# A change to a kernel

A Trainium2 kernel in raw Bass. Each change is traced through the code before it is run; then its result is given, and at the end why.

## The inputs

From the reference program:

~~~python
D_MODEL = 1024
BATCH = 1
SEQ = 2048
DEPTH = 1
GRID_W = 64
CTX_LEN = 256
M_HEADS = 4
M_HEAD_DIM = D_MODEL // M_HEADS
M_WIDTH = M_HEADS * M_HEAD_DIM
P_GROUPS = 4
P_WIDTH = D_MODEL // 2
P_GROUP_DIM = P_WIDTH // P_GROUPS
POOL_WINDOWS = (2, 4, 8, 16)
CHUNK = 128
N_DIR = 2
N_GATE_COLS = N_DIR * 2 * M_HEADS
N_BRANCH = 2
IN_SIZES = (M_WIDTH, M_WIDTH, M_WIDTH, M_WIDTH, M_WIDTH, N_GATE_COLS, P_WIDTH, P_WIDTH, N_BRANCH * D_MODEL)
IN_WIDTH = sum(IN_SIZES)
EPS = 1e-6
M_INIT = -1e30
kernel_name = 'hybrid_mlstm_pool_flow_block'
_drawn_inputs = setup_inputs
def setup_inputs(seed: int = 0) -> dict:
    key = jax.random.key(seed)
    ks = jax.random.split(key, 20)
    def nrm(k, shape, s):
        return jax.random.normal(k, shape, jnp.float32) * s
    i_b = nrm(ks[8], (DEPTH, N_DIR, 1, M_HEADS), 0.1)
    f_b = jnp.linspace(3.0, 6.0, M_HEADS, dtype=jnp.float32) + nrm(ks[9], (DEPTH, N_DIR, 1, M_HEADS), 0.1)
    return {
        'x': nrm(ks[0], (BATCH, SEQ, D_MODEL), 1.0),
        'c': nrm(ks[1], (BATCH, D_MODEL), 1.0),
        'ctx': nrm(ks[2], (BATCH, CTX_LEN, D_MODEL), 1.0),
        'c_ctx': nrm(ks[3], (D_MODEL,), 1.0),
        'norm_w': 1.0 + nrm(ks[4], (DEPTH, D_MODEL), 0.02),
        'ada_w': nrm(ks[5], (DEPTH, D_MODEL, 3 * D_MODEL), 0.5 * D_MODEL ** -0.5),
        'ada_b': nrm(ks[6], (DEPTH, 3 * D_MODEL), 0.01),
        'in_w': nrm(ks[7], (DEPTH, D_MODEL, IN_WIDTH), D_MODEL ** -0.5),
        'gate_b': jnp.concatenate([i_b, f_b], axis=2).reshape(DEPTH, N_GATE_COLS),
        'head_norm_w': 1.0 + nrm(ks[10], (DEPTH, M_WIDTH), 0.02),
        'pool_w': nrm(ks[11], (DEPTH, P_GROUPS, P_GROUP_DIM, P_GROUP_DIM), P_GROUP_DIM ** -0.5),
        'pool_scale': 1.0 + nrm(ks[12], (DEPTH, P_WIDTH), 0.1),
        'branch_m_w': nrm(ks[13], (DEPTH, M_WIDTH, D_MODEL), M_WIDTH ** -0.5),
        'branch_p_w': nrm(ks[14], (DEPTH, P_WIDTH, D_MODEL), P_WIDTH ** -0.5),
        'out_w': nrm(ks[15], (DEPTH, D_MODEL, D_MODEL), D_MODEL ** -0.5),
        'final_norm_w': 1.0 + nrm(ks[16], (D_MODEL,), 0.02),
    }
def setup_inputs(seed=0):
    import zlib
    import numpy as np
    out = dict(_drawn_inputs(seed))
    spreads = {}
    factors = {'ctx': 22.337,
     'c_ctx': 39.923,
     'norm_w': 8.0,
     'ada_b': 8.0,
     'head_norm_w': 64.0,
     'pool_scale': 5.643,
     'final_norm_w': 8.224}
    for name, (base, spread) in spreads.items():
        noise = np.random.default_rng([zlib.crc32(name.encode()), seed]).standard_normal(out[name].shape)
        drawn = base * np.exp(spread * noise) if base else spread * noise
        out[name] = __import__('jax').numpy.asarray(drawn.astype(out[name].dtype))
    for name, factor in factors.items():
        out[name] = (out[name] * factor).astype(out[name].dtype)
    return out
~~~

## The kernel

This version passes the check below. Parts that the changes do not touch are left out, as marked.

~~~python
import numpy as np
from contextlib import ExitStack
import concourse.bass as bass
from concourse import mybir
from concourse.alu_op_type import AluOpType as ALU
FP32 = mybir.dt.float32
FP32R = mybir.dt.float32r
ACT = mybir.ActivationFunctionType
P = 128
D = 1024
KT = D // P
SEQ, CTX = 2048, 256
TOK = CTX + SEQ
NX, NC = SEQ // P, CTX // P
NCH = NX + NC
GRID_W = 64
GRID_H = SEQ // GRID_W
HEADS = 4
# ... lines 19 to 25 left out
GATE0 = 5 * D
NGATE = 16
POOL0 = GATE0 + NGATE
ZP0 = POOL0 + PW
GM0 = ZP0 + PW
GP0 = GM0 + D
TQ = 512
NTQ = SEQ // TQ
VW = HD + 2
NQ = 5
def f32(ap):
    return ap.bitcast(FP32)
def hybrid_block(nc, x, c, ctx, c_ctx, norm_w, ada_w, ada_b, in_w, gate_b, head_norm_w, pool_w,
                 pool_scale, branch_m_w, branch_p_w, out_w, final_norm_w, out):
# ... lines 40 to 46 stand in the diff
    ends_d = scratch("ends_d", (2, 2, HEADS * NCH))
    mprev_d = scratch("mprev_d", (2, HEADS * NCH))
    negm_d = scratch("negm_d", (2, NCH, HEADS, P))
    cols_d = scratch("cols_d", (P, 2, NCH, NQ, HEADS))
    u_d = scratch("u_d", (KT, P, SEQ))
    gm_d = scratch("gm_d", (KT, P, SEQ))
    gp_d = scratch("gp_d", (KT, P, SEQ))
    xe_d = scratch("xe_d", (2, P, KT, SEQ // 2))
    p_d = scratch("p_d", (PG, P, SEQ))
    zp_d = scratch("zp_d", (PG, P, SEQ))
    mix_d = scratch("mix_d", (PG, P, SEQ))
    h_d = scratch("h_d", (NX, P, D))
    hsum_d = scratch("hsum_d", (NX, P, D))
    in_v = in_w[0].rearrange("(j p) n -> p j n", p=P)
    ada_v = ada_w[0].rearrange("(j p) n -> p j n", p=P)
    with ExitStack() as top:
        def sem(name):
            return top.enter_context(nc.semaphore(name))
        def keep(name, shape, dt=FP32):
            return top.enter_context(nc.sbuf_tensor(name, shape, dt))
        ident = keep("ident", [P, P])
        vcol = keep("vcol", [P, 64])
        mgate = keep("mgate", [P, KT])
        bank = [top.enter_context(nc.psum_tensor(f"bank{n}", [P, TQ], FP32)) for n in range(2)]
        upair = top.enter_context(nc.psum_tensor("bank2", [P, 2, TQ], FP32))
        bank += [upair[:, b, :] for b in range(2)]
        xypair = top.enter_context(nc.psum_tensor("bank4", [P, 2, TQ], FP32))
        bank += [xypair[:, b, :] for b in range(2)]
        bank += [top.enter_context(nc.psum_tensor(f"bank{n}", [P, TQ], FP32)) for n in range(6, 8)]
        HALF = SEQ // 2
        late = top.enter_context(ExitStack())
# ... lines 78 to 86 stand in the diff
                return xlate[part][:, k, t0 - CTX - HALF:t0 - CTX - HALF + w]
# ... lines 88 to 99 stand in the diff
        done_with = []
        with ExitStack() as ph:
            def sb(name, shape, dt=FP32):
                return ph.enter_context(nc.sbuf_tensor(name, shape, dt))
# ... lines 104 to 117 stand in the diff
            rt = sb("rt", [P, NCH])
            rstd = sb("rstd", [P, NCH])
            newton = sb("newton", [P, 3, NCH])
            wg = sb("wg", [P, KT, NGATE])
            th = sb("th", [P, 2 * KT])
            s1 = sb("s1", [P, 2 * KT])
            sc = sb("sc", [P, KT, 2])
            modA = sb("modA", [P, KT, 2])
            modB = sb("modB", [P, KT, 2])
            sc1 = sb("sc1", [P, KT, 2])
            v_loaded = sem1("v_loaded"); aw_loaded = [sem1(f"aw_loaded{n}") for n in range(WS1)]
            x_loaded = [sem1(f"x_loaded{n}") for n in range(XS)]
# ... lines 130 to 210 stand in the diff
                act.activation(th[:, :], vcol[:, VR["c"]:VR["c"] + 2 * KT], ACT.Tanh, scale=0.5).then_inc(c_tanh, 1)
                def squares(*tiles_):
                    for n in tiles_:
# ... lines 214 to 228 stand in the diff
                        act.wait_ge(x_turned, m + 1)
                        if g == 0 and j == 0:
# ... lines 231 to 245 stand in the diff
                dve.tensor_copy(vcol[:, 0:NV], bank[0][:, 0:NV]).then_inc(vcol_made, 1)
                dve.wait_ge(vcol_made, 1)
                dve.wait_ge(c_tanh, 1)
                dve.scalar_tensor_tensor(out=s1[:, :], in0=th[:, :], scalar=1.0,
                                         in1=vcol[:, VR["c"]:VR["c"] + 2 * KT], op0=ALU.add,
                                         op1=ALU.mult).then_inc(vcol_made, 1)
                dve.wait_ge(vcol_made, 2)
                dve.tensor_scalar(sc[:, :, :], s1[:, :].rearrange("p (a j) -> p j a", a=2), 0.5, None,
                                  ALU.mult).then_inc(c_ready, 1)
                def scales(g):
                    a, b = first[g], first[g + 1]
                    dve.wait_ge(squared, b)
                    dve.tensor_scalar(ms[:, a:b], ss[:, a:b], 1.0 / D, EPS, ALU.mult, ALU.add).then_inc(norm_dve, 1)
                    dve.wait_ge(rooted, g + 1)
                    dve.reciprocal(rstd[:, a:b], rt[:, a:b]).then_inc(norm_dve, 1)
                    for n, (dst, in0, in1) in enumerate(((newton[:, 0], rstd, ms), (newton[:, 1], newton[:, 0], rstd))):
                        dve.wait_ge(norm_dve, GSTEP * g + 2 + n)
                        dve.tensor_tensor(dst[:, a:b], in0[:, a:b], in1[:, a:b], ALU.mult).then_inc(norm_dve, 1)
                    dve.wait_ge(norm_dve, GSTEP * g + 4)
# ... lines 265 to 291 stand in the diff
                    last = dve.tensor_tensor(sc1[:, :, a], mod[:, KT:2 * KT, a],
                                             vcol[:, VR["ada"] + KT:VR["ada"] + 2 * KT], ALU.add)
                last.then_inc(mod_dve, 1)
                dve.wait_ge(mod_dve, 1)
                for a in range(2):
                    dve.scalar_tensor_tensor(out=modA[:, :, a], in0=sc1[:, :, a], scalar=1.0,
                                             in1=vcol[:, VR["norm"]:VR["norm"] + KT], op0=ALU.add,
# ... lines 299 to 306 stand in the diff
                        dve.tensor_copy(xn(0, j, t0, n), y[:, m % YS, 0:n]).then_inc(y_split, 1)
# ... lines 308 to 320 stand in the diff
                dve.tensor_scalar(vcol[:, VR["pool"]:VR["pool"] + PG], vcol[:, VR["pool"]:VR["pool"] + PG],
                                  0.5, None, ALU.mult)
                dve.tensor_scalar(vcol[:, VR["head"]:VR["head"] + KT], vcol[:, VR["head"]:VR["head"] + KT],
                                  0.25, None, ALU.mult)
        weights = top.enter_context(ExitStack())
        wraw = weights.enter_context(nc.sbuf_tensor("wraw", [P, 2, KT, P], FP32))
        wh = weights.enter_context(nc.sbuf_tensor("wh", [P, 2, KT, P], FP32R))
        wl = weights.enter_context(nc.sbuf_tensor("wl", [P, 2, KT, P], FP32R))
        wpair = wraw[:, :, :, :].rearrange("p a k f -> p (a k f)").rearrange("p (k f) -> p k f", k=KT)
        pair_loaded = sem("pair_loaded")
        HC = HEADS * NCH
        with ExitStack() as ph:
            def sb(name, shape, dt=FP32):
                return ph.enter_context(nc.sbuf_tensor(name, shape, dt))
            qks = sb("qks", [P, 2, 4, 2, P], FP32R)
            ymaj = sb("ymaj", [P, 2, TQ])
            kts = sb("kts", [P, 2, 4, P])
# ... lines 338 to 344 stand in the diff
            gt = [sb(f"gt{d}", [HC, P]) for d in range(2)]
            gm = [sb(f"gm{d}", [HC, P]) for d in range(2)]
            gq = [pz[0:HC, d * NQ * P:(d + 1) * NQ * P].rearrange("p (q t) -> p q t", q=NQ) for d in range(2)]
            zeros = sb("zeros", [HC, P])
            ce = [sb(f"ce{d}", [HEADS, 2, NCH]) for d in range(2)]
            cm = [sb(f"cm{d}", [HEADS, NCH]) for d in range(2)]
            mprev = [sb(f"mprev{d}", [HC, 1]) for d in range(2)]
            nmend = [sb(f"nmend{d}", [HC, 1]) for d in range(2)]
            colst = sb("colst", [P, NCH, NQ, HEADS])
            dexp = [sb(f"dexp{d}", [HC, 1]) for d in range(2)]
            R_LF, R_CUM, R_A, R_ENDS = 3, 5, 7, 9
            R_CARRY = R_ENDS + 6
            R_M = R_CARRY + 2
# ... lines 358 to 364 stand in the diff
            gpieces = [(0, CTX)] + [(CTX + TQ * n, TQ) for n in range(NTQ)]
            AT = {"decay": 1, "carry": 3, "weights": 5, "columns": 7}
            w_loaded = [sem(f"w_loaded{n}") for n in range(2)]
            w_hi = sem("w_hi"); w_lo = sem("w_lo")
# ... lines 369 to 379 left out
            PIECES = [(u, t, kind, t0, w) for u, (t, kind) in enumerate(UNITS)
# ... lines 381 to 397 left out
            def _(sp):
                def scan_pair():
                    sp.wait_ge(w_hi, HEADS * NU + 2)
                    sp.wait_ge(w_lo, HEADS * NU + 2)
                    sp.dma_start(wpair, in_v[:, :, O0:O0 + 2 * P]).then_inc(pair_loaded, 16)
# ... lines 403 to 410 left out
                def store_turned(i, m):
                    u, t, kind, t0, w = PIECES[m]
# ... lines 413 to 421 left out
                def body(i, ahead):
                    for m, (u, t, kind, t0, w) in enumerate(PIECES):
# ... lines 424 to 435 left out
                        if kind in "ps":
                            a = npz[m]
                            sp.wait_ge(piece_read, i * NPC + (m + 1 + 4))
                            sp.dma_start((p_d if kind == "p" else zp_d)[i, :, t0 - CTX:t0 - CTX + w],
# ... lines 440 to 448 left out
                    sp.wait_ge(kt_stored[n], 16 * HEADS * nk[-1] // 2)
                    sp.wait_ge(v_stored[n], 32 * HEADS * nv[-1] // 2)
            @block.gpsimd
            def _(pool):
# ... lines 453 to 462 stand in the diff
                pool.wait_ge(r_dve, R_ENDS)
                for d in range(2):
                    e = P - 1 if d == 0 else 0
                    pool.dma_start(ends_d[d, 0].rearrange("(a b) -> a b", b=1), gm[d][:, e:e + 1]).then_inc(ends_st, 16)
                    pool.dma_start(ends_d[d, 1].rearrange("(a b) -> a b", b=1), gb[d][:, e:e + 1]).then_inc(ends_st, 16)
# ... lines 468 to 477 left out
                for d in range(2):
                    for h in range(HEADS):
                        pool.dma_start(negm_d[d, :, h, :], gt[d][h * NCH:(h + 1) * NCH, :]).then_inc(negm_st, 16)
# ... lines 481 to 483 left out
                for part in range(2):
                    pool.dma_start(xe_d[part], f32(xearly[part][:, :, CTX:CTX + HALF])).then_inc(xe_stored, 16)
# ... lines 486 to 489 left out
            def _(pe):
                pe.sem_inc(piece_done, NPC)
                pe.sem_inc(turned, 2)
                def turn(i, m):
                    u, t, kind, t0, w = PIECES[m]
# ... lines 495 to 500 left out
                    for b in range(w // P):
                        mm = pe.transpose(bank[4 + r % 2][:, b * P:(b + 1) * P],
                                          ymaj[:, r % 2, b * P:(b + 1) * P], ident[:, :])
                    mm.then_inc(turned, 1)
                def turn_rows():
                    pe.wait_ge(r_act, 8)
                    for d in range(2):
                        for q in range(NQ):
                            mm = pe.transpose(bank[6 + d][:, q * HC:(q + 1) * HC], gq[d][:, q, :], ident[0:HC, 0:HC])
                        mm.then_inc(q_turned, 1)
                pe.wait_ge(g_lo, 1)
                for n, (t0, w) in enumerate(gpieces):
# ... lines 513 to 521 stand in the diff
                        if m == 0 or PIECES[m - 1][0] != u:
                            pe.wait_ge(w_hi, i * NU + (u + 1 + 2))
                            pe.wait_ge(w_lo, i * NU + (u + 1 + 2))
                        pe.wait_ge(piece_read, i * NPC + (m + 1))
                        for k in range(KT):
                            for n, (a, b) in enumerate(((wh, 0), (wh, 1), (wl, 0))):
                                mm = pe.matmul(bank[m % 4][:, 0:w], a[:, u % 2, k, :], xn(b, k, t0, w),
                                               start=(k == 0 and n == 0), stop=(k == KT - 1 and n == 2))
                        mm.then_inc(piece_done, 1)
# ... lines 531 to 536 left out
            def _(act):
                act.sem_inc(w_hi, 2)
                def turned_hi(i, m):
                    u, t, kind, t0, w = PIECES[m]
                    if kind == "v":
# ... lines 542 to 544 left out
                        act.activation(vs[:, a % 2, 0:cw, 0, :],
                                       bank[4 + r % 2][:, 0:w].rearrange("p (c t) -> p c t", t=P),
                                       ACT.Copy).then_inc(v_hi, 1)
                def split_hi(i, u):
                    if isinstance(i, int) and i == HEADS - 1 and u >= NU:
                        act.wait_ge(pair_loaded, 16)
                        act.wait_ge(piece_done, i * NPC + unit_end(u - 2))
                        act.activation(wh[:, u % 2], wpair[:, :, (u - NU) * P:(u - NU + 1) * P], ACT.Copy).then_inc(w_hi, 1)
                        return
                    act.wait_ge(w_loaded[u % 2], i * (16 * NU // 2) + 16 * (u // 2 + 1))
                    if u >= 2:
# ... lines 556 to 562 stand in the diff
                    for d in range(2):
                        act.activation(gm[d][:, :], gt[d][:, :], ACT.Exp, scale=-1.0).then_inc(r_act, 1)
                    act.wait_ge(r_act, 4)
                    for d in range(2):
                        act.activation(gb[d][:, :], gm[d][:, :], ACT.Ln, bias=1.0).then_inc(r_act, 1)
                def weights():
                    act.wait_ge(r_dve, R_QUANT)
                    for d in range(2):
                        act.activation(gq[d][:, 1, :], gm[d][:, :], ACT.Exp, bias=mprev[d][:, 0:1], scale=-1.0)
                        act.activation(gq[d][:, 2, :], gf[d][:, :], ACT.Exp, scale=-1.0)
                        act.activation(gq[d][:, 3, :], gi[d][:, :], ACT.Exp, bias=nmend[d][:, 0:1])
                        act.activation(gq[d][:, 4, :], zeros[:, :], ACT.Exp, bias=dexp[d][:, 0:1]).then_inc(r_act, 1)
                split_hi(0, 0)
# ... lines 576 to 584 stand in the diff
                        scale = HD ** -0.5 if kind == "k" else 1.0
                        if kind in "qk":
                            a, cw = nqk[m], w // P
                            act.wait_ge(piece_done, i * NPC + (NPC + m + 1))
                            if kind == "k":
                                act.wait_ge(turned, i * ntr[-1] + (ntr[m] + 1))
                                act.activation(ymaj[:, ntr[m] % 2, 0:w], bank[m % 4][:, 0:w], ACT.Copy,
                                               scale=scale).then_inc(y_copied, 1)
                            act.wait_ge(qk_stored[a % 2], i * (16 * nqk[-1] // 2) + 16 * (a // 2))
                            act.activation(qks[:, a % 2, 0:cw, 0, :],
                                           bank[m % 4][:, 0:w].rearrange("p (c t) -> p c t", t=P),
                                           ACT.Copy, scale=scale).then_inc(qk_hi, 1)
# ... lines 597 to 611 left out
            def _(dve):
# ... lines 613 to 615 left out
                def turned_lo(i, m):
                    u, t, kind, t0, w = PIECES[m]
                    r, cw = ntr[m], w // P
                    src = bank[4 + r % 2][:, 0:w].rearrange("p (c t) -> p c t", t=P)
                    if kind == "k":
# ... lines 621 to 623 left out
                        dve.tensor_copy(kts[:, a % 2, 0:cw], src).then_inc(turned_read, 1)
                    else:
                        a = nv[m]
                        dve.wait_ge(v_hi, i * nv[-1] + (a + 1))
                        dve.tensor_tensor(vs[:, a % 2, 0:cw, 1, :], src, f32(vs[:, a % 2, 0:cw, 0, :]),
                                          ALU.subtract).then_inc(turned_read, 1)
                def split_lo(i, u):
                    dve.wait_ge(w_hi, i * NU + (u + 1 + 2))
                    raw = wraw[:, u % 2]
                    if isinstance(i, int) and i == HEADS - 1 and u >= NU:
# ... lines 634 to 639 stand in the diff
                                                 op0=ALU.min, op1=ALU.subtract).then_inc(r_dve, 1)
                    dve.wait_ge(r_dve, R_LF)
                    fwd = [slice(None), slice(None, None, -1)]
                    for d in range(2):
                        s = fwd[d]
                        dve.tensor_tensor_scan(gb[d][:, s], zeros[:, :], gf[d][:, s], 0.0, ALU.add,
                                               ALU.add).then_inc(r_dve, 1)
                    dve.wait_ge(r_dve, R_CUM)
                    for d in range(2):
                        dve.tensor_tensor(gi[d][:, :], gi[d][:, :], gb[d][:, :], ALU.subtract).then_inc(r_dve, 1)
                    dve.wait_ge(r_dve, R_A)
                    for d in range(2):
                        s = fwd[d]
                        dve.tensor_tensor_scan(gm[d][:, s], zeros[:, :], gi[d][:, s], -3e38, ALU.add,
                                               ALU.max).then_inc(r_dve, 1)
                def carry():
                    dve.wait_ge(ends_ld, 32)
                    for d in range(2):
                        order = list(range(NCH)) if d == 0 else list(range(NC - 1, -1, -1)) + list(range(NCH - 1, NC - 1, -1))
                        dve.memset(cm[d][:, order[0]:order[0] + 1], M_INIT).then_inc(r_dve, 1)
                        if d == 0:
                            dve.wait_ge(r_dve, R_ENDS + 1)
                            dve.tensor_tensor_scan(cm[0][:, 1:NCH], ce[0][:, 0, 0:NCH - 1], ce[0][:, 1, 0:NCH - 1],
                                                   M_INIT, ALU.max, ALU.add).then_inc(r_dve, 1)
                        else:
                            dve.wait_ge(r_dve, R_ENDS + 3)
                            dve.tensor_tensor_scan(cm[1][:, 0:1], ce[1][:, 0, 1:2], ce[1][:, 1, 1:2],
                                                   M_INIT, ALU.max, ALU.add).then_inc(r_dve, 1)
                            dve.wait_ge(r_dve, R_ENDS + 4)
                            dve.tensor_tensor_scan(cm[1][:, NCH - 1:NCH], ce[1][:, 0, 0:1], ce[1][:, 1, 0:1],
                                                   cm[1][:, 0:1], ALU.max, ALU.add).then_inc(r_dve, 1)
                            dve.wait_ge(r_dve, R_ENDS + 5)
                            dve.tensor_tensor_scan(cm[1][:, NCH - 2:NC - 1:-1], ce[1][:, 0, NCH - 1:NC:-1],
                                                   ce[1][:, 1, NCH - 1:NC:-1], cm[1][:, NCH - 1:NCH],
                                                   ALU.max, ALU.add).then_inc(r_dve, 1)
                def exponents():
                    dve.wait_ge(mp_ld, 32)
                    for d in range(2):
                        dve.tensor_scalar(gm[d][:, :], gm[d][:, :], mprev[d][:, 0:1], None, ALU.max).then_inc(r_dve, 1)
                    dve.wait_ge(r_dve, R_M)
                    for d in range(2):
                        e = P - 1 if d == 0 else 0
                        dve.tensor_scalar(gt[d][:, :], gm[d][:, :], -1.0, None, ALU.mult).then_inc(r_dve, 1)
                        dve.tensor_scalar(nmend[d][:, :], gm[d][:, e:e + 1], -1.0, None, ALU.mult).then_inc(r_dve, 1)
                    for d in range(2):
                        dve.tensor_tensor(gf[d][:, :], gb[d][:, :], gm[d][:, :], ALU.add).then_inc(r_dve, 1)
                        dve.tensor_copy(gq[d][:, 0, :], gi[d][:, :]).then_inc(r_dve, 1)
                    dve.wait_ge(r_dve, R_NEGM + 4)
                    for d in range(2):
                        dve.tensor_scalar(gf[d][:, :], gf[d][:, :], -88.0, None, ALU.max).then_inc(r_dve, 1)
# ... lines 690 to 741 left out
        with ExitStack() as ph:
            def sb(name, shape, dt=FP32):
                return ph.enter_context(nc.sbuf_tensor(name, shape, dt))
            NCHAIN = 2 * HEADS
            CTX_STEPS = [(cc, h, d) for cc in range(NC) for h in range(HEADS) for d in range(2)]
            STEPS = [(n, h, d) for n in range(NX) for h in range(HEADS) for d in range(2)]
            NCS, NL = len(CTX_STEPS), len(STEPS)
            NHALF = NL // 2
            QS, KS, VS, SS = 4, 3, 4, 4
# ... lines 751 to 783 left out
            g_stored = [sem(f"g4_stored{n}") for n in range(2)]
# ... lines 785 to 801 left out
            XBANK, YBANK, SBANK = bank[4], bank[5], bank[6:8]
# ... lines 803 to 805 left out
            PIECES = [(trip, 2 * n + e, kind, e, tq) for trip in range(NTRIP)
# ... lines 807 to 846 left out
            def _(sp):
# ... lines 848 to 885 left out
                def store_piece(m):
                    trip, u, kind, e, tq = PIECES[m]
                    t0 = tokens(m)
# ... lines 889 to 896 left out
                def store_h(l):
                    n, h, d = STEPS[l]
                    sp.wait_ge(fin, 5 * (l + 1))
                    dst = h_d if l < NHALF else hsum_d
# ... lines 901 to 913 left out
                for t in range(LEAD):
                    for s in range(VS + CPS * (t - 1) if t else 0, min(VS + CPS * t, NCS)):
                        cc, h, d = CTX_STEPS[s]
# ... lines 917 to 960 left out
            def _(pe):
# ... lines 962 to 968 left out
                def score(l, n):
                    b, ka, qa = SCORES[n]
                    mm = pe.matmul(SBANK[l % 2][:, 0:P], k_t[:, l % KS, b, ka, :], q_t[:, l % QS, b, qa, :],
# ... lines 972 to 974 left out
                def update(s, L, V, ubank):
                    pe.wait_ge(ek_hi, s + 1)
                    pe.wait_ge(ek_lo, s + 1)
                    for b in range(HB):
                        for n, (e_, va) in enumerate(((ek_h, 0), (ek_h, 1), (ek_l, 0))):
                            mm = pe.matmul(ubank[:, b, 0:VW], e_[:, L, b * P:(b + 1) * P],
# ... lines 981 to 1002 left out
                def piece_matmul(x):
# ... lines 1004 to 1016 left out
                    mm = pe.matmul(bank[m % 2][:, :], a[:, u % 2, k, :], xlate[part][:, k, tq * TQ:(tq + 1) * TQ],
# ... lines 1018 to 1042 left out
            def _(act):
# ... lines 1044 to 1098 left out
                for t in range(NSLOT):
                    l = t - LEAD
                    if t < LEAD:
                        for s in range(CPS * t, CPS * t + CPS):
                            cc, h, d = CTX_STEPS[s]
# ... lines 1104 to 1134 left out
            def _(dve):
# ... lines 1136 to 1143 left out
                def context_update(s):
                    cc, h, d = CTX_STEPS[s]
# ... lines 1146 to 1219 left out
                for t in range(NSLOT):
                    l = t - LEAD
                    if t < LEAD:
                        for s in range(CPS * t, CPS * t + CPS):
                            cc, h, d = CTX_STEPS[s]
# ... lines 1225 to 1252 left out
            def _(pool):
# ... lines 1254 to 1280 left out
                def row_sums(src, dst, w):
                    step = 1
                    while step < w:
# ... lines 1284 to 1289 left out
                        src, dst, step = dst, src, 2 * step
                    return src, dst
                def col_sums(src, dst, w):
                    step, nr = 1, GRID_H // PARTS
                    while step < w:
# ... lines 1295 to 1300 left out
                        src, dst, step = dst, src, 2 * step
# ... lines 1302 to 1339 left out
        with ExitStack() as ph:
            def sb(name, shape, dt=FP32):
                return ph.enter_context(nc.sbuf_tensor(name, shape, dt))
# ... lines 1343 to 1397 left out
            ASIDE = bank[6]
# ... lines 1399 to 1417 left out
            def _(sp):
# ... lines 1419 to 1444 left out
                def gates(i, n, kind):
# ... lines 1446 to 1453 left out
                    src = gp_d if kind == "p" else gm_d
# ... lines 1455 to 1525 left out
            def _(pe):
                def turn_hidden(i, q):
# ... lines 1528 to 1531 left out
                    for j in range(KT):
                        mm = pe.transpose(bank[4 + j // 4][:, (j % 4) * P:(j % 4 + 1) * P],
                                          hsum[:, q, j * P:(j + 1) * P], ident[:, :])
                    mm.then_inc(h_turned, 1)
                def group(i, g):
# ... lines 1537 to 1543 left out
                    for n, (a, b) in enumerate(((pw_h, mix_h), (pw_h, mix_l), (pw_l, mix_h))):
                        mm = pe.matmul(bank[2 + g % 2][:, :], a[:, g, :], b[:, g % 2, :], start=(n == 0), stop=(n == 2))
                    mm.then_inc(mix_done, 1)
                def products(dst, w, b, col, kt, ready):
                    for k in range(kt):
                        ready(k)
                        for r, (a, c) in enumerate(((0, 0), (0, 1), (1, 0))):
                            mm = pe.matmul(dst[:, :], w[a][:, k, col:col + P], b[c][:, k, :],
# ... lines 1552 to 1581 left out
                def output_unit(i, n):
# ... lines 1583 to 1592 left out
                    def part(dst, k, q):
                        at = slice((Q + q) * P, (Q + q + 1) * P)
                        for r, (a, c) in enumerate(((m_h, 0), (m_h, 1), (m_l, 0))):
                            mm = pe.matmul(dst[:, q * W:(q + 1) * W].rearrange("p (a f) -> p a f", a=2), a[:, k, at],
                                           w[c][:, :, k, :], start=(k == 0 and r == 0), stop=(k == KT - 1 and r == 2))
                        return mm
                    if n == 0:
                        for k in range(KT):
# ... lines 1601 to 1603 left out
                            mm = part(ASIDE, k, 1)
# ... lines 1605 to 1607 left out
                    for q in range(2):
                        for k in range(KT):
                            mm = part(ASIDE if last and q else bank[n % 2], k, q)
# ... lines 1611 to 1643 left out
                def squares(i, q):
                    t = i * QT + q
                    act.wait_ge(h_loaded[q], 16 * (i + 1))
                    for h in range(HEADS):
                        if t or h:
                            act.wait_ge(h_act, t * HACT + h)
                        act.activation(junk_h[:, :], hsum[:, q, h * HD:(h + 1) * HD], ACT.Square,
                                       accum_out=hss[:, 0, q % 2, h:h + 1]).then_inc(h_act, 1)
                    act.wait_ge(h_dve, t * HSTEP + 1)
                    act.activation(hss[:, 2, q % 2], hss[:, 1, q % 2], ACT.Sqrt).then_inc(h_act, 1)
# ... lines 1654 to 1976 left out
~~~

## The check

Each version is built for the chip and then run in the instruction-level simulator with its race detector on. The run must end, and the outputs must be finite and agree with the reference within bounds. A version can fail by a data race, a semaphore race, a deadlock, NaN or inf, wrong values, a read of memory that it has not written, or a refusal by the build. The simulator fills memory that was never written with NaN and refuses most reads of bytes that still belong to an earlier tile.

## Change 1, to the kernel above

~~~diff
--- before.py
+++ after.py
@@ -40,7 +40,7 @@
     x, ctx, out = x[0], ctx[0], out[0]
     def scratch(name, shape):
         return nc.dram_tensor(name, shape, FP32, kind="Internal").ap()
-    gates_d = scratch("gates_d", (NGATE, TOK))
+    gates_d = scratch("gates_d", (2 * NGATE, TOK))
     qk_d = scratch("qk_d", (HEADS, 2, HB, P, NCH, 2, P))
     vk_d = scratch("vk_d", (NCH, HEADS, P, 3, HD))
     s_d = scratch("s_d", (HEADS, NX, P, P))
@@ -78,9 +78,8 @@
         early = top.enter_context(ExitStack())
         xlate = [late.enter_context(nc.sbuf_tensor(f"xlate{n}", [P, KT, HALF], FP32R, side="right")) for n in range(2)]
         xearly = [early.enter_context(nc.sbuf_tensor(f"xearly{n}", [P, KT, CTX + HALF], FP32R, side="right")) for n in range(2)]
-        wgh = early.enter_context(nc.sbuf_tensor("wgh", [P, KT, NGATE], FP32R, side="right"))
-        wgl = early.enter_context(nc.sbuf_tensor("wgl", [P, KT, NGATE], FP32R, side="right"))
-        gbias = early.enter_context(nc.sbuf_tensor("gbias", [NGATE, 1], FP32, side="right"))
+        wgs = early.enter_context(nc.sbuf_tensor("wgs", [P, KT, 2 * NGATE], FP32R, side="right"))
+        gbias = early.enter_context(nc.sbuf_tensor("gbias", [2 * NGATE, 1], FP32, side="right"))
         g_loaded = sem("g_loaded"); g_hi = sem("g_hi"); g_lo = sem("g_lo")
         def xn(part, k, t0, w):
             if t0 >= CTX + HALF:
@@ -88,12 +87,9 @@
             return xearly[part][:, k, t0:t0 + w]
         VR = {"norm": 0, "ada": 8, "head": 32, "pool": 40, "c": 44, "cc": 52}
         NV = 60
-        AS = 128
-        NAS, TS = 3 * D // AS, AS // P
-        NEARLY = 2 * NAS // 3
+        NF, NEARLY = 3 * KT, 2 * KT
         def later(g):
-            n = NEARLY + 2 * (g - 1)
-            return range(n, n + 2) if g >= 1 else ()
+            return range(NEARLY + 2 * (g - 1), NEARLY + 2 * g) if g >= 1 else ()
         groups = [(CTX // P, 0, 1, ctx)] + [(TQ // P, CTX + TQ * n, 0, x) for n in range(NTQ)]
         tiles = [(g, r) for g, (w, *_) in enumerate(groups) for r in range(w)]
         first = [sum(w for w, *_ in groups[:g]) for g in range(len(groups) + 1)]
@@ -104,14 +100,12 @@
             def sem1(name):
                 done_with.append(nc.alloc_semaphore(name))
                 return done_with[-1]
-            XS, YS, GS = 9, 2, 8
-            WS1 = 3
+            XS, YS, WS1 = 10, 2, 3
+            NSC, QT1 = 3, TQ // P
             vrow = sb("vrow", [NV, P])
-            aw = sb("aw", [P, WS1, KT, AS])
+            aw = sb("aw", [P, WS1, KT, P])
             xt = sb("xt", [P, XS, D])
-            junk = sb("junk1", [P, D], mybir.dt.bfloat16)
-            mrow = sb("mrow", [2, 2, AS])
-            diag = sb("diag", [P, GS, P])
+            diag = sb("diag", [P, 2 * QT1, P])
             y = sb("y", [P, YS, TQ])
             ss = sb("ss", [P, NCH])
             ms = sb("ms", [P, NCH])
@@ -130,81 +124,87 @@
             ident_made = sem1("ident_made"); v_turned = sem1("v_turned"); vcol_made = sem1("vcol_made")
             c_tanh = sem1("c_tanh"); c_ready = sem1("c_ready"); aw_used = sem1("aw_used")
             mod_dve = sem1("mod_dve"); squared = sem1("squared"); rooted = sem1("rooted")
-            norm_dve = sem1("norm_dve"); diag_made = sem1("diag_made"); row_made = sem1("row_made")
-            row_turned = sem1("row_turned"); x_turned = sem1("x_turned")
-            y_made = sem1("y_made"); y_split = sem1("y_split")
+            norm_dve = sem1("norm_dve"); x_scaled = sem1("x_scaled"); diag_made = sem1("diag_made"); x_turned = sem1("x_turned")
+            y_made = sem1("y_made"); y_split = sem1("y_split"); gz = sem1("gz")
             GSTEP = 6
+            XBANKS = [bank[n] for n in (0, 2, 3, 6)]
+            mod, mod_gate = (b[:, 0:4 * KT].rearrange("p (f a) -> p f a", a=2) for b in (bank[1], bank[7]))
             block = ph.enter_context(nc.Block())
             @block.sync
             def _(sp):
-                for key, src in (("norm", norm_w[0]), ("ada", ada_b[0]), ("head", head_norm_w[0]),
-                                 ("pool", pool_scale[0]), ("c", c[0]), ("cc", c_ctx)):
+                def weights_in(f):
+                    if f >= WS1:
+                        sp.wait_ge(aw_used, f - WS1 + 1)
+                    sp.dma_start(aw[:, f % WS1], ada_v[:, :, f * P:(f + 1) * P]).then_inc(aw_loaded[f % WS1], 16)
+                def rows_in(n):
+                    g, r = tiles[n]
+                    if n >= XS:
+                        sp.wait_ge(x_turned, KT * (tiles[n - XS][0] + 1))
+                    t0 = r * P + (0 if g == 0 else groups[g][1] - CTX)
+                    sp.dma_start(xt[:, n % XS, :], groups[g][3][t0:t0 + P, :]).then_inc(x_loaded[n % XS], 16)
+                for key, src in (("c", c[0]), ("cc", c_ctx), ("norm", norm_w[0]), ("ada", ada_b[0]),
+                                 ("head", head_norm_w[0]), ("pool", pool_scale[0])):
                     rows = src.shape[0] // P
                     sp.dma_start(vrow[VR[key]:VR[key] + rows, :],
                                  src.rearrange("(a b) -> a b", b=P)).then_inc(v_loaded, 16)
-                for n in range(NAS):
-                    if n == NEARLY:
-                        sp.dma_start(wg[:, :, :], in_v[:, :, GATE0:GATE0 + NGATE]).then_inc(g_loaded, 16)
-                        sp.dma_start(gbias[:, :], gate_b[0].rearrange("(a b) -> a b", b=1)).then_inc(g_loaded, 16)
-                    if n >= WS1:
-                        sp.wait_ge(aw_used, n - WS1 + 1)
-                    sp.dma_start(aw[:, n % WS1], ada_v[:, :, n * AS:(n + 1) * AS]).then_inc(aw_loaded[n % WS1], 16)
+                for f in range(NEARLY):
+                    weights_in(f)
+                    if 4 <= f < 4 + XS:
+                        rows_in(f - 4)
+                sp.wait_ge(gz, 1)
+                sp.dma_start(gbias[0:NGATE, :], gate_b[0].rearrange("(a b) -> a b", b=1)).then_inc(g_loaded, 16)
+                sp.dma_start(wg[:, :, :], in_v[:, :, GATE0:GATE0 + NGATE]).then_inc(g_loaded, 16)
+                for g in range(1, len(groups)):
+                    for n in range(XS, NCH):
+                        if tiles[n - XS][0] == g - 1:
+                            rows_in(n)
+                    for f in later(g):
+                        weights_in(f)
             @block.gpsimd
             def _(pool):
                 nc.gpsimd.memset(ident[:, :], 0.0).then_inc(ident_made, 1)
                 pool.wait_ge(ident_made, 1)
                 nc.gpsimd.affine_select(out=ident[:, :], in_=ident[:, :], compare_op=ALU.not_equal, fill=1.0,
                                         base=0, pattern=[[-1, P]], channel_multiplier=1).then_inc(ident_made, 1)
-                for n, (g, r) in enumerate(tiles):
-                    if 2 <= n < XS:
-                        pool.wait_ge(aw_used, n - 1)
-                    if n >= XS:
-                        back = tiles[n - XS][0]
-                        pool.wait_ge(x_turned, KT * (back + 1))
-                    src = groups[g][3]
-                    row = (n - first[g]) * P + (0 if g == 0 else groups[g][1] - CTX)
-                    pool.dma_start(xt[:, n % XS, :], src[row:row + P, :]).then_inc(x_loaded[n % XS], 16)
+                pool.memset(gbias[:, :], 0.0).then_inc(gz, 1)
+                for n in range(first[NSC]):
+                    pool.wait_ge(norm_dve, GSTEP * (tiles[n][0] + 1))
+                    pool.tensor_scalar(xt[:, n % XS, :], xt[:, n % XS, :], rstd[:, n:n + 1], None, ALU.mult).then_inc(x_scaled, 1)
             @block.tensor
             def _(pe):
                 pe.wait_ge(ident_made, 2)
                 pe.wait_ge(v_loaded, 16 * 6)
                 pe.transpose(bank[0][:, 0:NV], vrow[:, :], ident[0:NV, 0:NV]).then_inc(v_turned, 1)
                 pe.wait_ge(c_ready, 1)
-                def modulation(n):
-                    pe.wait_ge(aw_loaded[n % WS1], 16 * (n // WS1 + 1))
-                    if n >= 2:
-                        pe.wait_ge(row_made, n - 1)
+                def modulation(f):
+                    pe.wait_ge(aw_loaded[f % WS1], 16 * (f // WS1 + 1))
+                    dst = mod[:, f] if f < NEARLY else mod_gate[:, f - NEARLY]
                     for k in range(KT):
-                        mm = pe.matmul(bank[6 + n % 2][0:2, 0:AS], sc[:, k, :], aw[:, n % WS1, k, :],
-                                       start=(k == 0), stop=(k == KT - 1))
+                        mm = pe.matmul(dst, aw[:, f % WS1, k, :], sc[:, k, :], start=(k == 0), stop=(k == KT - 1))
                     mm.then_inc(aw_used, 1)
-                def turn_row(n):
-                    pe.wait_ge(row_made, n + 1)
-                    for t in range(TS):
-                        f = n * TS + t
-                        mm = pe.transpose(bank[1][:, 2 * f:2 * f + 2], mrow[:, n % 2, t * P:(t + 1) * P], ident[0:2, 0:2])
-                    mm.then_inc(row_turned, 1)
-                for n in range(NEARLY):
-                    modulation(n)
-                    if n >= 1:
-                        turn_row(n - 1)
-                turn_row(NEARLY - 1)
+                for f in range(NEARLY):
+                    modulation(f)
                 for g, (w, t0, kind, _) in enumerate(groups):
                     for j in range(KT):
                         m = KT * g + j
-                        pe.wait_ge(diag_made, first[g + 1])
-                        if m >= 2:
-                            pe.wait_ge(y_made, m - 1)
+                        if j == 0:
+                            if g < NSC:
+                                pe.wait_ge(x_scaled, first[g + 1])
+                            else:
+                                pe.wait_ge(diag_made, QT1 * (g - NSC + 1))
+                        if m >= 4:
+                            pe.wait_ge(y_made, m - 3)
                         for r in range(w):
                             n = first[g] + r
-                            mm = pe.matmul(bank[2 + m % 2][:, r * P:(r + 1) * P], xt[:, n % XS, j * P:(j + 1) * P],
-                                           diag[:, n % GS, :], start=True, stop=True)
+                            dst, src = XBANKS[m % 4][:, r * P:(r + 1) * P], xt[:, n % XS, j * P:(j + 1) * P]
+                            if g < NSC:
+                                mm = pe.transpose(dst, src, ident[:, :])
+                            else:
+                                mm = pe.matmul(dst, src, diag[:, n - first[NSC], :], start=True, stop=True)
                         mm.then_inc(x_turned, 1)
-                        for r, n in enumerate(later(g)):
+                        for r, f in enumerate(later(g)):
                             if j == 2 * r + 3:
-                                modulation(n)
-                            if j == 2 * r + 5:
-                                turn_row(n)
+                                modulation(f)
             @block.scalar
             def _(act):
                 act.wait_ge(vcol_made, 1)
@@ -214,15 +214,17 @@
                         act.wait_ge(x_loaded[n % XS], 16 * (n // XS + 1))
                         if n >= 1:
                             act.wait_ge(squared, n)
-                        act.activation(junk[:, :], xt[:, n % XS, :], ACT.Square,
+                        act.activation(xypair[:, :, :], xt[:, n % XS, :].rearrange("p (a t) -> p a t", a=2), ACT.Square,
                                        accum_out=ss[:, n:n + 1]).then_inc(squared, 1)
                 def root(g):
                     act.wait_ge(norm_dve, GSTEP * g + 1)
                     a, b = first[g], first[g + 1]
                     act.activation(rt[:, a:b], ms[:, a:b], ACT.Sqrt).then_inc(rooted, 1)
-                for g in range(2):
+                for g in range(NSC):
                     squares(*range(first[g], first[g + 1]))
                     root(g)
+                act.wait_ge(g_loaded, 32)
+                act.activation(wgs[:, :, 0:NGATE], wg[:, :, :], ACT.Copy).then_inc(g_hi, 1)
                 for g, (w, t0, kind, _) in enumerate(groups):
                     for j in range(KT):
                         m = KT * g + j
@@ -231,15 +233,13 @@
                             act.wait_ge(mod_dve, 3)
                         if m >= YS:
                             act.wait_ge(y_split, 2 * (m - YS + 1))
-                        act.activation(y[:, m % YS, 0:w * P], bank[2 + m % 2][:, 0:w * P], ACT.Identity,
+                        act.activation(y[:, m % YS, 0:w * P], XBANKS[m % 4][:, 0:w * P], ACT.Identity,
                                        bias=modB[:, j, kind:kind + 1], scale=modA[:, j, kind:kind + 1]).then_inc(y_made, 1)
-                        if g >= 1 and g + 1 < len(groups):
-                            if j < TQ // P:
-                                squares(first[g + 1] + j)
-                            elif j == TQ // P:
+                        if NSC - 1 <= g and g + 1 < len(groups):
+                            if 2 <= j < 2 + QT1:
+                                squares(first[g + 1] + j - 2)
+                            elif j == 2 + QT1:
                                 root(g + 1)
-                act.wait_ge(g_loaded, 32)
-                act.activation(wgh[:, :, :], wg[:, :, :], ACT.Copy).then_inc(g_hi, 1)
             @block.vector
             def _(dve):
                 dve.wait_ge(v_turned, 1)
@@ -265,27 +265,11 @@
                     dve.tensor_scalar(newton[:, 2, a:b], newton[:, 1, a:b], -0.5, 1.5, ALU.mult, ALU.add).then_inc(norm_dve, 1)
                     dve.wait_ge(norm_dve, GSTEP * g + 5)
                     dve.tensor_tensor(rstd[:, a:b], rstd[:, a:b], newton[:, 2, a:b], ALU.mult).then_inc(norm_dve, 1)
-                    dve.wait_ge(norm_dve, GSTEP * g + 6)
-                    if g >= 2:
-                        dve.wait_ge(x_turned, KT * (g - 1))
-                    for n in range(a, b):
-                        dve.tensor_scalar(diag[:, n % GS, :], ident[:, :], rstd[:, n:n + 1], None,
-                                          ALU.mult).then_inc(diag_made, 1)
-                def copy_row(n):
-                    dve.wait_ge(aw_used, n + 1)
-                    if n >= 2:
-                        dve.wait_ge(row_turned, n - 1)
-                    dve.tensor_copy(mrow[:, n % 2, :], bank[6 + n % 2][0:2, 0:AS]).then_inc(row_made, 1)
-                copy_row(0)
-                copy_row(1)
-                scales(0)
-                for n in range(2, 10):
-                    copy_row(n)
-                scales(1)
-                for n in range(10, NEARLY):
-                    copy_row(n)
-                dve.wait_ge(row_turned, NEARLY)
-                mod = bank[1][:, 0:6 * KT].rearrange("p (f a) -> p f a", a=2)
+                for g in range(NSC):
+                    scales(g)
+                dve.wait_ge(g_hi, 1)
+                dve.tensor_tensor(wgs[:, :, NGATE:2 * NGATE], wg[:, :, :], f32(wgs[:, :, 0:NGATE]), ALU.subtract).then_inc(g_lo, 1)
+                dve.wait_ge(aw_used, NEARLY)
                 for a in range(2):
                     dve.tensor_tensor(modB[:, :, a], mod[:, 0:KT, a], vcol[:, VR["ada"]:VR["ada"] + KT],
                                       ALU.add)
@@ -299,8 +283,6 @@
                                              op1=ALU.mult).then_inc(mod_dve, 1)
                 for g, (w, t0, kind, _) in enumerate(groups):
                     for j in range(KT):
-                        if g >= 1 and g + 1 < len(groups) and j == TQ // P + 1:
-                            scales(g + 1)
                         m = KT * g + j
                         dve.wait_ge(y_made, m + 1)
                         n = w * P
@@ -308,13 +290,14 @@
                         dve.wait_ge(y_split, 2 * m + 1)
                         dve.tensor_tensor(xn(1, j, t0, n), y[:, m % YS, 0:n], f32(xn(0, j, t0, n)),
                                           ALU.subtract).then_inc(y_split, 1)
-                        for r, n in enumerate(later(g)):
-                            if j == 2 * r + 3:
-                                copy_row(n)
-                dve.wait_ge(g_hi, 1)
-                dve.tensor_tensor(wgl[:, :, :], wg[:, :, :], f32(wgh[:, :, :]), ALU.subtract).then_inc(g_lo, 1)
-                dve.wait_ge(row_turned, NAS)
-                dve.tensor_tensor(mgate[:, :], mod[:, 2 * KT:3 * KT, 0],
+                        if NSC - 1 <= g and g + 1 < len(groups) and j == 2 + QT1:
+                            scales(g + 1)
+                            dve.wait_ge(norm_dve, GSTEP * (g + 2))
+                            for n in range(first[g + 1], first[g + 2]):
+                                dve.tensor_scalar(diag[:, n - first[NSC], :], ident[:, :], rstd[:, n:n + 1], None,
+                                                  ALU.mult).then_inc(diag_made, 1)
+                dve.wait_ge(aw_used, NF)
+                dve.tensor_tensor(mgate[:, :], mod_gate[:, 0:KT, 0],
                                   vcol[:, VR["ada"] + 2 * KT:VR["ada"] + 3 * KT], ALU.add).then_inc(mod_dve, 1)
                 dve.wait_ge(mod_dve, 4)
                 dve.tensor_scalar(mgate[:, :], mgate[:, :], 0.5, None, ALU.mult).then_inc(mod_dve, 1)
@@ -338,7 +321,7 @@
             vs = sb("vs", [P, 2, 4, 2, P], FP32R)
             pz = sb("pz", [P, 3 * TQ])
             pzs, tz = pz[:, 0:2 * TQ].rearrange("p (a t) -> p a t", a=2), pz[:, 2 * TQ:3 * TQ]
-            grow = pz[0:NGATE, 0:TQ]
+            grow = pz[0:2 * NGATE, :].rearrange("p (a t) -> p a t", a=3)
             gi = [sb(f"gi{d}", [HC, P]) for d in range(2)]
             gf = [sb(f"gf{d}", [HC, P]) for d in range(2)]
             gb = [sb(f"gb{d}", [HC, P]) for d in range(2)]
@@ -358,7 +341,7 @@
             R_NEGM = R_M + 4
             R_QUANT = R_NEGM + 8
             g_done = sem("g_done")
-            g_row = sem("g_row"); g_stored = sem("g_stored"); g_back = sem("g_back"); r_act = sem("r_act")
+            g_row = sem("g_row"); g_stored = sem("g_stored"); g_back = sem("g_back"); g_sum = sem("g_sum"); r_act = sem("r_act")
             r_dve = sem("r_dve"); ends_st = sem("ends_st"); ends_ld = sem("ends_ld"); mp_st = sem("mp_st")
             mp_ld = sem("mp_ld"); negm_st = sem("negm_st"); q_turned = sem("q_turned"); q_cols = sem("q_cols")
             cols_st = sem("cols_st")
@@ -453,10 +436,10 @@
                 nc.clear_and_free_semaphores(done_with)
                 for n, (t0, w) in enumerate(gpieces):
                     pool.wait_ge(g_row, n + 1)
-                    pool.dma_start(gates_d[:, t0:t0 + w], grow[:, 0:w]).then_inc(g_stored, 16)
+                    pool.dma_start(gates_d[:, t0:t0 + w], grow[:, n % 3, 0:w]).then_inc(g_stored, 16)
                 pool.wait_ge(g_stored, 16 * len(gpieces))
                 for d in range(2):
-                    for k, dst in ((0, gi[d]), (1, gf[d])):
+                    for k, dst in ((0, gi[d]), (1, gf[d]), (NGATE // HEADS, gm[d]), (NGATE // HEADS + 1, gb[d])):
                         r = 2 * HEADS * d + HEADS * k
                         pool.dma_start(dst[:, :], gates_d[r:r + HEADS, :].rearrange("h (c t) -> (h c) t", t=P))\
                             .then_inc(g_back, 16)
@@ -513,9 +496,10 @@
                     if n >= 2:
                         pe.wait_ge(g_row, n - 1)
                     for k in range(KT):
-                        for n3, (a, b) in enumerate(((wgh, 0), (wgh, 1), (wgl, 0))):
-                            mm = pe.matmul(bank[6 + n % 2][0:NGATE, 0:w], a[:, k, :], xn(b, k, t0, w),
-                                           start=(k == 0 and n3 == 0), stop=(k == KT - 1 and n3 == 2))
+                        pe.matmul(bank[6 + n % 2][0:2 * NGATE, 0:w], wgs[:, k, :], xn(0, k, t0, w),
+                                  start=(k == 0), stop=False)
+                        mm = pe.matmul(bank[6 + n % 2][0:NGATE, 0:w], wgs[:, k, 0:NGATE], xn(1, k, t0, w),
+                                       start=False, stop=(k == KT - 1))
                     mm.then_inc(g_done, 1)
                 def body(i, ahead):
                     for m, (u, t, kind, t0, w) in enumerate(PIECES):
@@ -556,7 +540,7 @@
                         act.wait_ge(piece_done, i * NPC + unit_end(u - 2))
                     act.activation(wh[:, u % 2], wraw[:, u % 2], ACT.Copy).then_inc(w_hi, 1)
                 def decay_logs():
-                    act.wait_ge(g_back, 64)
+                    act.wait_ge(g_sum, 4)
                     for d in range(2):
                         act.activation(gt[d][:, :], gf[d][:, :], ACT.Abs).then_inc(r_act, 1)
                     act.wait_ge(r_act, 2)
@@ -576,9 +560,9 @@
                 split_hi(0, 1)
                 for n, (t0, w) in enumerate(gpieces):
                     act.wait_ge(g_done, n + 1)
-                    if n >= 1:
-                        act.wait_ge(g_stored, 16 * n)
-                    act.activation(grow[:, 0:w], bank[6 + n % 2][0:NGATE, 0:w], ACT.Identity,
+                    if n >= 3:
+                        act.wait_ge(g_stored, 16 * (n - 2))
+                    act.activation(grow[:, n % 3, 0:w], bank[6 + n % 2][0:2 * NGATE, 0:w], ACT.Identity,
                                    bias=gbias[:, 0:1]).then_inc(g_row, 1)
                 def body(i, ahead):
                     for m, (u, t, kind, t0, w) in enumerate(PIECES):
@@ -634,6 +618,10 @@
                         raw = wpair[:, :, (u - NU) * P:(u - NU + 1) * P]
                     dve.tensor_tensor(wl[:, u % 2], raw, f32(wh[:, u % 2]), ALU.subtract).then_inc(w_lo, 1)
                 def decays():
+                    dve.wait_ge(g_back, 128)
+                    for d in range(2):
+                        dve.tensor_tensor(gi[d][:, :], gi[d][:, :], gm[d][:, :], ALU.add).then_inc(g_sum, 1)
+                        dve.tensor_tensor(gf[d][:, :], gf[d][:, :], gb[d][:, :], ALU.add).then_inc(g_sum, 1)
                     dve.wait_ge(r_act, 6)
                     for d in range(2):
                         dve.scalar_tensor_tensor(out=gf[d][:, :], in0=gf[d][:, :], scalar=0.0, in1=gb[d][:, :],
~~~

### Trace

1. Hunks in order.
   - `gates_d` grows to 32 rows. `wgs` replaces `wgh`/`wgl`, and `gbias` becomes 32 rows.
   - `NF`, `NEARLY` and `later` are redefined. `XS` becomes 10, `NSC` is 3, `junk`/`mrow` go, and `diag` keeps 8 slots.
   - `row_made`/`row_turned` go; `x_scaled` and `gz` arrive. The banks become `XBANKS` (0, 2, 3, 6), `mod` (1) and `mod_gate` (7).
   - Row loads move to SP. The Pool scales `xt` in place. PE modulation is turned round, with weights stationary.
   - ACT squares write `xypair`. DVE order is rearranged and `mod_gate` feeds `mgate`.
   - `grow` becomes a three-slot view of `pz`. The Pool stores slot `n % 3` and reads eight blocks back. Gate matmuls become 32 rows plus 16 rows. `g_sum` is added, and the ACT wait on `g_stored` is loosened.

2. Does first-phase SBUF still fit? Bytes per partition:
   - `xlate` 65536 + `xearly` 81920 + `wgs` 1024 + `gbias` about 32 = 148512.
   - `ident`, `vcol`, `mgate` add 800: 149312.
   - `vrow` 512, `aw` 12288, `xt` 40960, `diag` 4096, `y` 4096 give 211264.
   - The statistics add 504, `wg` 512 and six small tiles 384: 212664, or about 212768 with 32-byte padding.

   The Trainium skill's SBUF page leaves about 208 KiB usable, 212992 bytes. It fits narrowly, and builder-held constants are not visible.

3. Do modulation groups disturb each other? Each `f` writes two columns with `start=(k == 0)`, which clears the bank's bits but keeps data. Groups run one after another, so finished columns survive. `mod` covers 16 × 2 = 32 columns and `mod_gate` uses 16. DVE reads bank 1 after `aw_used` 16, and later writes go to bank 7, read after `aw_used` 24. Bank 0's `vcol` copy precedes `c_ready`. No conflict remains there.

4. Loads and turning, by hand. SP issues f = 0..15; f = 3 waits `aw_used` 1, and rows 0..9 follow f = 4..13. Then n = 10, 11 wait `x_turned` 8, n = 12..15 wait 16, n = 16, 17 wait 24. PE at group 1, j = 3 needs f = 16, issued after `x_turned` 8, already met. ACT at group 2, j = 2..5 squares n = 10..13, whose loads need at most 16, met by group 1. At group 3 it needs 24, met by group 2. No cycle appears.

5. Is the in-place scaling ordered? `first[NSC]` is 2 + 4 + 4 = 10, so slots 0..9 are scaled once. The Pool waits `norm_dve` 6, 12, 18, which is the last of six increments per group, after `squared`, hence after the square's read and the load. PE waits `x_scaled` 2, 6, 10. Groups 3 and 4 use `diag_made` 4 and 8, slots 0..3 and 4..7. The rotation wait `y_made` ≥ m - 3 frees bank m % 4 (m = 4 waits 1). Ordered throughout.

6. Can the new root or `g_hi` waits deadlock? ACT at group 2, j = 6 issues `y`, then waits `norm_dve` 19. DVE splits that `y`, then issues `scales(3)`. Early on, DVE finishes `scales(2)` before waiting `g_hi`; ACT needs only `g_loaded` 32, which SP supplies after `gz` and f = 15. Both chains advance.

7. Gate weights: ACT writes columns 0:16 of `wgs`, DVE writes 16:32 after `g_hi`, and PE waits `g_lo` 1. `gbias` is zeroed over 32 rows, then rows 0:16 are loaded after `gz`. The matmul starts on 32 rows and adds `xn(1)` on rows 0:16. Rows 16:32 never receive `stop=True`; the skill's PSUM page says the last-matmul flag has no observable effect on hardware. Values come out right: high and low weights times the high part, plus high times the low part.

8. Read-back: k = 4 and 5 give r = 16 + 8d and 20 + 8d, the low-weight rows for `gi` and `gf`. `g_back` 8 × 16 = 128 matches. `gm` and `gb` are consumed by the sums before ACT rewrites them past `g_sum` 4.

9. The `grow` ring. ACT has `if n >= 3:` then `act.wait_ge(g_stored, 16 * (n - 2))`; the Pool has `pool.dma_start(gates_d[:, t0:t0 + w], grow[:, n % 3, 0:w]).then_inc(g_stored, 16)` after only `g_row` n + 1. Trips:
   - n = 0, 1, 2: ACT writes slots 0, 1, 2 with no wait on `g_stored`. The Pool may issue all three stores.
   - n = 3: ACT waits 16 and overwrites slot 0, still possibly read by store 0.
   - n = 4: ACT waits 32 and overwrites slot 1.

   Does 16 mean store 0 is done? There is one `g_stored` for all stores. Up to three are in flight, each adding sixteen separate ones.

10. The removed wait was `16 * n` for every n ≥ 1, which held at most one store in flight, so each value named one store. Nothing printed now replaces that: the Pool does not wait between stores, and `g_row` orders only the producer. The skill's DMA page says engines finish independently and that a shared semaphore can fill from a later DMA before an earlier one lands. So 16 can be reached as, for example, 12 from store 0 and 4 from store 1. The wait is met by different increments, and slot 0 can be rewritten under store 0. Other rotating loads here, such as `aw_loaded[f % WS1]`, use one semaphore per slot; this ring does not.

11. Later use of `pz` as `gq`: the DVE writes follow `g_back`, which follows the Pool's wait for all 80 of `g_stored`. That total is unambiguous. Other body writers of `pz` are partly left out.

12. Weighing: the narrow space sum fits on paper, and the first phase is ordered. The ambiguous `g_stored` wait at n = 3 is present by construction and is met in the gate loop at the start of the second phase. The overwrite of slot 0 under store 0 follows from the same gap, but the counting fault is the root and is what a detector should name first. The forecast is a semaphore race on `g_stored`.

Verdict before the run: it fails with a semaphore race (chance of passing: 10 in 100).

### Result

The version failed with a semaphore race.

~~~text
SemaphoreRace: Activation (I-5201) waits for semaphore $136 g_stored >= 16, which can be met by Pool (I-1790) (incremented it to 16) and also by Pool (I-1794) (incremented it to 48): on hardware the wait may pass after either.
~~~

## Trying a fix

Steps 9 and 10 found this: the Activation wait `g_stored >= 16` is the one at n = 3, and Pool's I-1790 and I-1794, reaching 16 and 48, are by that count stores 0 and 2. Each slot of `grow` needs its own semaphore, which keeps the three-slot ring.

~~~diff
--- before.py
+++ after.py
@@ -342,5 +342,6 @@
             R_QUANT = R_NEGM + 8
             g_done = sem("g_done")
-            g_row = sem("g_row"); g_stored = sem("g_stored"); g_back = sem("g_back"); g_sum = sem("g_sum"); r_act = sem("r_act")
+            g_row = sem("g_row"); g_stored = [sem(f"grow_stored{n}") for n in range(3)]
+            g_back = sem("g_back"); g_sum = sem("g_sum"); r_act = sem("r_act")
             r_dve = sem("r_dve"); ends_st = sem("ends_st"); ends_ld = sem("ends_ld"); mp_st = sem("mp_st")
             mp_ld = sem("mp_ld"); negm_st = sem("negm_st"); q_turned = sem("q_turned"); q_cols = sem("q_cols")
@@ -437,6 +438,7 @@
                 for n, (t0, w) in enumerate(gpieces):
                     pool.wait_ge(g_row, n + 1)
-                    pool.dma_start(gates_d[:, t0:t0 + w], grow[:, n % 3, 0:w]).then_inc(g_stored, 16)
-                pool.wait_ge(g_stored, 16 * len(gpieces))
+                    pool.dma_start(gates_d[:, t0:t0 + w], grow[:, n % 3, 0:w]).then_inc(g_stored[n % 3], 16)
+                for n in range(3):
+                    pool.wait_ge(g_stored[n], 16 * len(gpieces[n::3]))
                 for d in range(2):
                     for k, dst in ((0, gi[d]), (1, gf[d]), (NGATE // HEADS, gm[d]), (NGATE // HEADS + 1, gb[d])):
@@ -562,5 +564,5 @@
                     act.wait_ge(g_done, n + 1)
                     if n >= 3:
-                        act.wait_ge(g_stored, 16 * (n - 2))
+                        act.wait_ge(g_stored[n % 3], 16 * (n // 3))
                     act.activation(grow[:, n % 3, 0:w], bank[6 + n % 2][0:2 * NGATE, 0:w], ACT.Identity,
                                    bias=gbias[:, 0:1]).then_inc(g_row, 1)
~~~

Slots 0, 1 and 2 take 2, 2 and 1 stores, so the final waits are 32, 32 and 16. At n = 3 and 4 only stores 0 and 1 can raise the awaited semaphore to 16, because stores 3 and 4 follow the overwrite through `g_row`. Two more semaphores are needed, and a left-out use of this `g_stored` would break. A fault hidden behind this one, in the first phase or the summed gates, is the larger risk. Chance of passing: 83 in 100.

The patched version passed the check.

The run confirms that per-slot semaphores remove the race and that no other fault stops the check; it does not say how a chip behaves, as the patched version was not run on one. The patch cures the fault: every wait names the stores of one slot. The three-slot ring and the rest of the change stay, at the price of two more semaphores and three final waits. That no left-out line uses the `grow` ring's `g_stored` was a guess, which the build now bears out.

## Why change 1 failed

The rule, on the DMA page named in step 10, is one semaphore per in-flight slot. Before the change, ACT's `act.wait_ge(g_stored, 16 * n)` for every n ≥ 1 let only one store be in flight, so a shared count was enough.

A chip running the failing version could overwrite slot 0 while store 0 still reads it and put wrong gate values into `gates_d`; that was not run.

The trace in hindsight. The trace's forecast was right, and steps 9 and 10 decided it. The second fault named in step 9, slot 0 overwritten under store 0, is absent from the patched version, whose ACT waits on that slot's own semaphore. The patched version keeps the rest of the change, so its pass settles for the check the narrow space sum of step 2, the missing `stop=True` of step 7 and the deadlock questions that steps 4 and 6 answered with no. Step 2 allowed for unseen builder-held constants, and step 11 left unprinted writers of `pz` open; the passing run showed no fault from either.

To carry over. When a single DMA staging buffer becomes a ring of slots, check whether several stores can now be in flight on one semaphore; where neither the wait nor the counted stores come before the later ones, a wait for a partial count names no particular store. Give each slot its own semaphore, or order each later store after the wait or after the stores that it counts.
